# A change to a kernel

A Trainium2 kernel in raw Bass. Each change is traced through the code before it is run; then its result is given, and at the end why.

## The inputs

From the reference program:

~~~python
D_MODEL = 1024
BATCH = 1
SEQ = 512
DEPTH = 1
GRID_W = 64
CTX_LEN = 256
CTX_CHUNK = 64
N_MOD = 6
EPS = 1e-6
HG_HEADS = 8
HG_HEAD_K = 128
HG_HEAD_V = D_MODEL // HG_HEADS
HG_KEY = HG_HEADS * HG_HEAD_K
HG_VAL = HG_HEADS * HG_HEAD_V
GLA_HEADS = 4
GLA_KEY = D_MODEL // 2
GLA_VAL = D_MODEL
GLA_HEAD_K = GLA_KEY // GLA_HEADS
GLA_HEAD_V = GLA_VAL // GLA_HEADS
GLA_GATE_RANK = 16
GLA_GATE_NORMALIZER = 16.0
IN_SIZES = (HG_KEY, HG_KEY, HG_KEY, HG_VAL, HG_VAL,
            GLA_KEY, GLA_KEY, GLA_VAL, GLA_VAL, GLA_GATE_RANK, GLA_GATE_RANK,
            D_MODEL, D_MODEL)
D_IN = 3 * HG_KEY + 2 * HG_VAL + 2 * GLA_KEY + 2 * GLA_VAL + 2 * GLA_GATE_RANK + 2 * D_MODEL
PEER_HEADS = 8
PEER_N_KEYS = 128
PEER_EXPERTS = PEER_N_KEYS * PEER_N_KEYS
PEER_QUERY_DIM = 256
PEER_SUB_DIM = PEER_QUERY_DIM // 2
PEER_TOPK = 16
PEER_BLOCK = 128
DEPTH_2 = 2
N_MIXERS = 2
N_MLA = (DEPTH_2 + 1) // 2
N_SSM = DEPTH_2 // 2
MLA_HEADS = 8
QK_NOPE = 128
QK_ROPE = 64
V_DIM = 128
def setup_inputs(seed=0):
    out = dict(first_inputs(seed))
    for name, value in second_inputs(seed + 1).items():
        if name != "x":
            out[name + "_2"] = value
    return out
def setup_inputs(seed=0):
    import zlib
    import numpy as np
    out = dict(_drawn_inputs(seed))
    spreads = {}
    factors = {'ctx': 3.577,
     'c_ctx': 5.181,
     'ada_b': 3.529,
     'hgrn_norm_g': 4.296,
     'gla_gk_w': 3.053,
     'gla_gk_b': 8.0,
     'gla_norm_g': 5.169,
     'norm_ffn_g': 8.0,
     'peer_wq': 3.45,
     'peer_k1': 3.535,
     'peer_k2': 3.52,
     'peer_u': 3.854,
     'peer_v': 3.451,
     'mla_q_norm_2': 8.0,
     'mla_kv_norm_2': 8.0,
     'ssm_log_dt_2': 61.936,
     'ssm_a_re_2': 64.0,
     'ssm_a_im_2': 56.2,
     'ssm_b_re_2': 64.0,
     'ssm_b_im_2': 64.0,
     'ssm_c_re_2': 64.0,
     'ssm_c_im_2': 64.0,
     'ssm_b_glu_2': 64.0,
     'mlp_b1_2': 8.0,
     'mlp_b2_2': 6.099,
     'mod_mix_b_2': 8.0,
     'mod_ffn_b_2': 5.087,
     'ln_mix_b_2': 3.738,
     'ln_ffn_b_2': 3.894}
    for name, (base, spread) in spreads.items():
        noise = np.random.default_rng([zlib.crc32(name.encode()), seed]).standard_normal(out[name].shape)
        drawn = base * np.exp(spread * noise) if base else spread * noise
        out[name] = jnp.asarray(drawn.astype(out[name].dtype))
    for name, factor in factors.items():
        out[name] = (out[name] * factor).astype(out[name].dtype)
    return out
~~~

## The kernel

This version passes the check below. Parts that the changes do not touch are left out, as marked.

~~~python
import concourse.bass as bass
from concourse import mybir
from contextlib import ExitStack
import math
import numpy as np
F32 = mybir.dt.float32
U32 = mybir.dt.uint32
I32 = mybir.dt.int32
F32R = mybir.dt.float32r
ALU = mybir.AluOpType
ACT = mybir.ActivationFunctionType
AXX = mybir.AxisListType.X
P = 128
T = 512
TC = 256
D = 1024
KT = D // P
CH = 64
# ... lines 19 to 22 left out
HG_H, GLA_H = 8, 4
GLA_VT = 2
PEER_H, NKEY, TOPK = 8, 128, 16
TT = T // P
# ... lines 27 to 34 left out
VEC = {}
# ... lines 36 to 40 left out
MOD_TILES = 48 + 4 * 24
# ... lines 42 to 67 left out
class Phase:
    def __init__(self, nc, name):
        self.nc, self.name, self.ctx = nc, name, ExitStack()
    def __enter__(self):
        self.ctx.__enter__()
        return self
    def __exit__(self, *a):
        return self.ctx.__exit__(*a)
    def sb(self, name, shape, dt=F32):
        return self.ctx.enter_context(self.nc.sbuf_tensor(f"{self.name}_{name}", shape, dt))
    def banks(self, name, n=1):
        return self.ctx.enter_context(self.nc.psum_tensor(f"{self.name}_{name}", [P, n * 512], F32))
    def sems(self, *names):
        out = [self.nc.alloc_semaphore(f"{self.name}_{n}") for n in names]
        SPENT.extend(out)
        return out if len(out) > 1 else out[0]
    def block(self):
        return self.ctx.enter_context(self.nc.Block())
# ... lines 86 to 96 left out
    def __init__(self, nc, K, ph, d, first, tiles, R, vecs, ring=None, rows=None, prod=None):
        self.nc, self.K, self.d, self.first, self.tiles, self.vecs = nc, K, d, first, tiles, vecs
        V = len(vecs)
        self.ring = ph.sb("mod_ring", [P, R, D]) if ring is None else ring
        self.rows = ph.sb("c_rows", [P, V, D]) if rows is None else rows
        self.prod = ph.sb("mod_prod", [P, V, D]) if prod is None else prod
        self.ready = ph.sems(*[f"mod_in{i}" for i in range(R)])
# ... lines 104 to 106 left out
        for n, (row, _) in enumerate(self.vecs):
# ... lines 108 to 111 left out
        V = len(self.vecs)
# ... lines 113 to 120 left out
        V = len(self.vecs)
# ... lines 122 to 127 left out
        for u, (_, at) in enumerate(self.vecs):
# ... lines 129 to 133 left out
        V, n = len(self.vecs), self.tiles
# ... lines 135 to 137 left out
        for _, at in self.vecs:
# ... lines 139 to 142 left out
def front(nc, K, d):
    MT, BY_ROWS = 16, 6
    order = [n for pair in zip(range(BY_ROWS, 2 * BY_ROWS), range(BY_ROWS)) for n in pair] + list(range(2 * BY_ROWS, MT))
    with Phase(nc, "front") as ph:
        ring = ph.sb("ring", [P, MT, D])
# ... lines 148 to 154 left out
        rstd = ph.sb("rstd", [P, T])
# ... lines 156 to 159 left out
        ready = ph.sems(*[f"w_ready{n}" for n in range(MT)])
        c_in, vec_in, x_in0, x_in1, ctx_in, lb_in, lb_exp, sig, silu, sq_done, added, sum_done, ln_done, rstd_done, e_done, mod_done, v, g_step = ph.sems(
# ... lines 162 to 165 left out
        H = KT // 2
# ... lines 167 to 196 left out
        def _(pe):
            M = nc.tensor.matmul
            pe.wait_ge(silu, 1)
            for n in range(BY_ROWS, MT):
# ... lines 201 to 207 left out
                pe.wait_ge(ready[n], 16)
# ... lines 209 to 212 left out
        def _(act):
            A = nc.scalar.activation
            act.dma_start(K.vec[:], d["vec"]).then_inc(vec_in, 16)
# ... lines 216 to 224 left out
            def root(n):
                out, src = ((rstd[:], sums[:]), (rstd_c[:], sums_c[:, 0:TC]))[n]
                act.wait_ge(sum_done, n + 1)
                A(out, src, ACT.Ln, scale=1.0 / D, bias=EPS).then_inc(ln_done, 1)
                act.wait_ge(ln_done, n + 1)
                A(out, out, ACT.Exp, scale=-0.5).then_inc(rstd_done, 1)
            def row_sums(n):
                for u, at in enumerate((0, MOD_TILES)):
                    act.wait_ge(multiplied, 2 * n + u + 1)
                    A(prod[:, n % 2, u, :], prod[:, n % 2, u, :], ACT.Copy, accum_out=K.mod[:, at + n:at + n + 1]).then_inc(summed, 1)
# ... lines 235 to 240 left out
            for k in range(KT):
                act.wait_ge(added, max(k, 1))
                A(sq[:, k, 0:TC], K.hc[:, k, :], ACT.Square).then_inc(sq_done, 1)
# ... lines 244 to 250 left out
        def _(dve):
# ... lines 252 to 276 left out
            def multiply(n):
                dve.wait_ge(ready[n], 16)
                for u in range(2):
                    if n >= 2:
                        dve.wait_ge(summed, 2 * (n - 2) + u + 1)
                    V.tensor_tensor(prod[:, n % 2, u, :], ring[:, n, :], rows[:, u, :], ALU.mult).then_inc(multiplied, 1)
# ... lines 283 to 288 left out
            for k in range(KT):
                V.tensor_tensor(K.h[:, k, :], K.x[:, k, :], rstd[:], ALU.mult).then_inc(e_done, 1)
# ... lines 291 to 298 left out
            b, g0 = VEC["mod_b"][0], VEC["norm_mix_g"][0]
            ps = mod_ps[:, 0:2 * MT].rearrange("p (n u) -> p u n", u=2)
            for u, at in enumerate((0, MOD_TILES)):
                m, n = K.mod[:, at:at + BY_ROWS], K.mod[:, at + BY_ROWS:at + MT]
                st.do(V.tensor_tensor(m, m, K.vec[:, b:b + BY_ROWS], ALU.add))
                st.do(V.tensor_tensor(n, ps[:, u, BY_ROWS:MT], K.vec[:, b + BY_ROWS:b + MT], ALU.add))
            st.sync()
            for dst, at in ((K.gs_mix, 8), (K.gs_ctx, MOD_TILES + 8)):
                st.then(V.tensor_scalar(dst[:], K.mod[:, at:at + 8], 1.0, None, ALU.add))
# ... lines 308 to 314 stand in the diff
    WEIGHTED = [r for r in ROLES if r[0] != "z"]
    NT, NW = len(ROLES), len(WEIGHTED)
# ... lines 317 to 358 stand in the diff
        pkv = ph.banks("kv_ps", vt)
        kv = pkv[:].rearrange("p (n v) -> p n v", n=NPR)
        if hg:
            po = ph.banks("o_ps")
# ... lines 363 to 377 stand in the diff
            return H * NT + ROLES.index(r)
        def weight(H, r):
            return H * NW + WEIGHTED.index(r)
        def lat(n):
            return pg[:, n % 2 * T:(n % 2 + 1) * T]
        def con(n):
# ... lines 384 to 406 stand in the diff
            def transposes(h, i, src):
                pe.wait_ge(tr_stored, h * TRS + i)
                for b in range(NB):
                    last = nc.tensor.transpose(ptr[:, b * P:(b + 1) * P], src[:, b * P:(b + 1) * P], K.ident[:])
                    if b % 2:
                        yield
                last.then_inc(tr_done, 1)
            def values(h, u):
                pe.wait_ge(stored, role(h, f"v{u}") + 1)
                yield from transposes(h, u, v_sb[:, u, :])
            def square_sums(h):
                for u in range(vt):
                    pe.wait_ge(osq_done, h * vt + u + 1)
                    if u == 0:
                        pe.wait_ge(mask_done, 2 * h + 2)
                    last = M(psc[:], K.ones[:], (osq, rstd)[u][:], start=u == 0, stop=u == vt - 1)
                    yield
                last.then_inc(sum_done, 1)
            def scores(h, dr):
                pe.wait_ge(prep_done, 2 * h + dr + 1)
# ... lines 427 to 430 left out
                src, dst = (0, CH) if dr == 0 else (CH, 0)
# ... lines 432 to 440 left out
            def kvs(h, dr):
                pe.wait_ge(tr_stored, h * TRS + vt + dr + 1)
                if dr:
                    pe.wait_ge(state_done, 2 * h + 1)
                elif h:
                    pe.wait_ge(state_done, 2 * h)
                    if lora:
                        pe.wait_ge(y_done, h * vt)
# ... lines 449 to 457 left out
            def outputs(h):
# ... lines 459 to 461 left out
                if h:
                    pe.wait_ge(y_done, h * vt)
# ... lines 464 to 523 left out
            def product(H, r, pace):
                n, m = role(H, r), weight(H, r)
                pe.wait_ge(w_lo, m + 1)
                if n >= 2:
                    pe.wait_ge(stored, n - 1)
                end = False
                for part, (out, src) in enumerate(((lat(n), hp), (con(n), hcp))[:2 if r in WITH_CTX else 1]):
                    if part and n:
                        pe.wait_ge(stored, n)
                    for k in range(KT):
                        last = parts_product(nc, out, lambda a, k: wp[:, m % 2, a, k * P:(k + 1) * P],
                                             lambda a, k: src[:, a, k, :], (k,), k == 0, k == KT - 1)
                        if not end:
                            end = next(pace, r) == r
                last.then_inc(proj_done, 1)
                while not end:
                    end = next(pace, r) == r
            def first_products():
                pe.wait_ge(w_lo, 2)
                for k in range(KT):
                    pe.wait_ge(h_lo, k + 1)
                    for m in range(2):
                        parts_product(nc, lat(m), lambda a, k: wp[:, m, a, k * P:(k + 1) * P], lambda a, k: hp[:, a, k, :], (k,), k == 0,
                                      k == KT - 1)
                for m in range(2):
                    if m:
                        pe.wait_ge(stored, 1)
                    for k in range(KT):
                        pe.wait_ge(h_lo, KT + k + 1)
                        last = parts_product(nc, con(m), lambda a, k: wp[:, m, a, k * P:(k + 1) * P], lambda a, k: hcp[:, a, k, :], (k,),
                                             k == 0, k == KT - 1)
# ... lines 555 to 562 stand in the diff
                M(lat(n), w, gr[:, 0:T], start=True, stop=True)
# ... lines 564 to 589 stand in the diff
            st = Steps(act, a)
            def high(m):
                if m < heads * NW:
                    act.wait_ge(ready[m % R], 16 * (m // R + 1))
                    A(wp[:, m % 2, 0, :], ring[m % R], ACT.Copy).then_inc(w_hi, 1)
            def store(H, r, dst, func=ACT.Copy, done=None, **kw):
                n = role(H, r)
                act.wait_ge(proj_done, n + 1)
                if r in WITH_CTX:
                    ins = A(dst[:, T:N], con(n), func, **kw)
                    if done is not None:
                        ins.then_inc(done, 1)
                A(dst[:, 0:T], lat(n), func, **kw).then_inc(stored, 1)
                if r in WEIGHTED:
                    high(weight(H, r) + 2)
            def forget(H, dr):
                if H:
                    act.wait_ge(dif_done, 2 * H - 1 + dr)
                store(H, f"f{dr}", lg[:, dr, :], ACT.Sigmoid, sig_done)
            def log_forget(H, dr):
                act.wait_ge(key_done, 2 * H + dr + 1)
                A(lg[:, dr, :], lg[:, dr, :], ACT.Ln).then_inc(ln_done, 1)
            def low_rank(H, dr):
                if H:
                    act.wait_ge(dif_done, 2 * H - 1 + dr)
                at = VEC["gk_b"][0] + dr * GLA_H + H
                store(H, f"z{dr}", lg[:, dr, :], ACT.Identity, sig_done, bias=K.vec[:, at:at + 1])
            def log_sigmoid(H, dr):
                act.wait_ge(z_min, 2 * H + dr + 1)
                st.then(A(na[:], na[:], ACT.Exp))
                A(na[:], na[:], ACT.Ln, bias=1.0).then_inc(ln_done, 1)
            def exps(H, dr):
                act.wait_ge(dif_done, 2 * H + dr + 1)
                A(e_q[:, dr, :], e_k[:, dr, :], ACT.Exp, scale=scan_scale).then_inc(z_exp, 1)
                A(e_kd[:, dr, :], e_kd[:, dr, :], ACT.Exp, scale=scan_scale)
                A(e_x[:, dr, :], e_x[:, dr, :], ACT.Exp, scale=scan_scale)
                act.wait_ge(z_exp, 2 * H + dr + 1)
                A(e_k[:, dr, :], e_k[:, dr, :], ACT.Exp, scale=-scan_scale).then_inc(exp_done, 1)
            def query_decay(h):
                act.wait_ge(dif_done, 2 * h + 2)
                if h:
                    act.wait_ge(state_done, 2 * h)
                    act.wait_ge(o_done, h * vt)
# ... lines 633 to 637 left out
            def evict_values(h, u):
                act.wait_ge(tr_done, h * TRS + u + 1)
                A(vtok[:, :, u, :], ptr[:, 0:N].rearrange("p (b v) -> p b v", b=NB), ACT.Copy).then_inc(tr_stored, 1)
            def evict_keys(h, dr):
                act.wait_ge(tr_done, h * TRS + vt + dr + 1)
                A(ktok[:, dr].rearrange("p b v -> p (b v)"), ptr[:, 0:N], ACT.Copy).then_inc(tr_stored, 1)
            def squares(h):
                for u in range(vt):
                    act.wait_ge(o_done, h * vt + u + 1)
                    if u == 0 and h:
                        act.wait_ge(y_done, h * vt)
                    A((osq, rstd)[u][:], o_ps[u][:, 0:T], ACT.Square).then_inc(osq_done, 1)
            def root(h):
                act.wait_ge(sum_done, h + 1)
                A(rstd[:], psc[:], ACT.Ln, scale=1.0 / (P * vt), bias=EPS).then_inc(sum_read, 1)
                act.wait_ge(sum_read, h + 1)
                A(rstd[:], rstd[:], ACT.Exp, scale=-0.5).then_inc(rstd_done, 1)
            def gates(h):
                act.wait_ge(stored, role(h, f"g{vt - 1}") + 1)
                if h:
                    act.wait_ge(y_done, h * vt)
                A(sgate[:], g_sb[:], ACT.Sigmoid).then_inc(sg_done, 1)
            if hg:
                high(0)
                for src, dst in ((K.h, hp), (K.hc, hcp)):
                    for k in range(KT):
                        act.wait_ge(h_full, (0 if dst is hp else KT) + k + 1)
# ... lines 665 to 678 stand in the diff
                g = it - 2 if it >= 2 else None
                if lora and H is not None:
                    low_rank(H, 0)
                    low_rank(H, 1)
                if h is not None:
                    evict_values(h, 0)
                if lora and H is not None:
                    log_sigmoid(H, 0)
                if g is not None:
                    root(g)
                if lora and H is not None:
                    log_sigmoid(H, 1)
# ... lines 691 to 698 stand in the diff
                        gates(h)
                    if H is not None:
                        forget(H, 1)
                        log_forget(H, 0)
                        log_forget(H, 1)
                        if H:
                            act.wait_ge(q_ready, H)
# ... lines 706 to 711 stand in the diff
                        exps(H, 1)
                        if H:
                            act.wait_ge(sg_ready, H)
                        store(H, "g0", g_sb[:, 0, :])
                else:
                    if H is not None:
                        if H:
                            act.wait_ge(prep_done, 2 * H)
                        store(H, "k", key[:, 0, :])
# ... lines 721 to 723 left out
                    if H is not None:
                        if H:
                            act.wait_ge(q_ready, H)
                        store(H, "q", q_sb[:], scale=P ** -0.5)
                    if h is not None:
                        evict_keys(h, 0)
                    if H is not None:
                        store(H, "v0", v_sb[:, 0, :])
                        exps(H, 0)
                    if h is not None:
                        evict_keys(h, 1)
                    if H is not None:
                        store(H, "v1", v_sb[:, 1, :])
                        exps(H, 1)
                        if H:
                            act.wait_ge(sg_ready, H)
                        for u in range(vt):
# ... lines 741 to 746 stand in the diff
            st = Steps(dve, v)
            def forget(H, dr):
                dve.wait_ge(sig_done, 2 * H + dr + 1)
                dve.wait_ge(stored, role(H, f"f{dr}") + 1)
                col = H + dr * HG_H
                st.then(V.tensor_scalar(lg[:, dr, :], lg[:, dr, :], K.oml[:, col:col + 1], K.lb[:, col:col + 1], ALU.mult, ALU.add))
                V.tensor_scalar(key[:, dr, :], lg[:, dr, :], -1.0, 1.0, ALU.mult, ALU.add).then_inc(key_done, 1)
            def low_rank(H, dr):
                dve.wait_ge(sig_done, 2 * H + dr + 1)
                dve.wait_ge(stored, role(H, f"z{dr}") + 1)
                V.scalar_tensor_tensor(out=na[:], in0=lg[:, dr, :], scalar=-1.0, in1=lg[:, dr, :], op0=ALU.mult,
                                       op1=ALU.min).then_inc(z_min, 1)
                dve.wait_ge(ln_done, 2 * H + dr + 1)
                st.then(V.scalar_tensor_tensor(out=lg[:, dr, :], in0=lg[:, dr, :], scalar=0.0, in1=na[:], op0=ALU.min, op1=ALU.subtract))
            def differences(H, dr):
                if hg:
                    dve.wait_ge(ln_done, 2 * H + dr + 1)
                if H:
                    dve.wait_ge(tr_done, (H - 1) * TRS + vt + dr + 1)
# ... lines 766 to 776 left out
                src, dst = ((0, CH), (CH, 0))[dr]
# ... lines 778 to 789 left out
            def products(H, dr):
                dve.wait_ge(exp_done, 2 * H + dr + 1)
                k = key[:, dr if hg else 0, :]
                if lora:
                    dve.wait_ge(stored, role(H, "k") + 1)
                src, dst = ((0, CH), (CH, 0))[dr]
# ... lines 796 to 801 left out
                dve.wait_ge(stored, role(H, "q") + 1)
# ... lines 803 to 805 left out
            def query_decay(h):
                dve.wait_ge(q_exp, h + 1)
                V.tensor_tensor(q_dec[:], q_dec[:], q_sb[:].unsqueeze(1).to_broadcast([P, 2, T]), ALU.mult).then_inc(q_ready, 1)
            def mask(h, dr):
                dve.wait_ge(s_done, 2 * h + dr + 1)
                V.copy_predicated(score[:, dr, :].rearrange("p (n c) -> p n c", n=NPR),
                                  K.triu[:, dr].unsqueeze(1).to_broadcast([P, NPR, PR]),
                                  psc[:].rearrange("p (n c) -> p n c", n=NPR)).then_inc(mask_done, 1)
# ... lines 814 to 825 left out
            def gates(h):
                dve.wait_ge(sg_done, h + 1)
                V.tensor_tensor(sgate[:], sgate[:], g_sb[:], ALU.mult).then_inc(sg_ready, 1)
            def finish(h):
                dve.wait_ge(rstd_done, h + 1)
                for u in range(vt):
# ... lines 832 to 835 left out
                    V.tensor_tensor(y[:, h * vt + u, :], osq[:], sgate[:, u, :], ALU.mult).then_inc(y_done, 1)
                    dve.wait_ge(y_done, h * vt + u + 1)
            if hg:
                def modulated(n):
                    src, gain, shift = ((K.h, K.gs_mix, 0), (K.hc, K.gs_ctx, MOD_TILES))[n // KT]
                    k = n % KT
                    V.tensor_scalar(src[:, k, :], src[:, k, :], gain[:, k:k + 1], K.mod[:, shift + k:shift + k + 1], ALU.mult,
                                    ALU.add).then_inc(h_full, 1)
                def first_low(m):
                    dve.wait_ge(w_hi, m + 1)
                    V.tensor_tensor(wp[:, m, 1, :], ring[m], wp[:, m, 0, :].bitcast(F32), ALU.subtract).then_inc(w_lo, 1)
                modulated(0)
                for n in range(2 * KT):
                    src, dst = ((K.h, hp), (K.hc, hcp))[n // KT]
                    k = n % KT
                    if n + 1 < 2 * KT:
                        modulated(n + 1)
                    if n < 2:
# ... lines 854 to 862 stand in the diff
                h = it - 1 if 0 < it <= heads else None
                g = it - 2 if it >= 2 else None
                if lora and H is not None:
                    low_rank(H, 0)
                if g is not None:
                    finish(g)
                if lora and H is not None:
                    low_rank(H, 1)
                if h is not None:
# ... lines 872 to 877 stand in the diff
                        gates(h)
                        states(h, 0)
                    if H is not None:
                        forget(H, 1)
                        differences(H, 0)
                    if h is not None:
                        mask(h, 1)
# ... lines 885 to 906 left out
def mix_out(nc, K, d, yp, merged, merged_lo, merged_hi, ring):
    SIG, BRANCH, WO = (0, 2 * KT), (KT, 3 * KT), 4 * KT
    TILES, BANKS, AHEAD, SPARE = 5 * KT, 6, 3, 28
    with Phase(nc, "mix_out") as ph:
        raw, ready = K.out_slots.raw, K.out_slots.ready
        R = WeightSlots.R
        wp = ph.sb("w_parts", [P, 4, 2, KT * P], F32R)
# ... lines 914 to 919 left out
        M = Modulation(nc, K, ph, d, 16, 4 * KT, 3, [(0, 16)])
        MR = 3
        (x_in, w_hi, w_lo, used, y_hi, y_lo, sig_done, gated, product_done, m_full, m_hi, m_lo, x_done, sq_done, sq_added, sum_done,
         a) = ph.sems(
# ... lines 924 to 948 left out
        def _(sp):
            K.out_slots.load_first(sp, source)
            for n in range(R, TILES):
                sp.wait_ge(w_lo, n - R + 1)
                sp.dma_start(raw[:, n % R, :], source(n)).then_inc(ready[n % R], 16)
# ... lines 954 to 960 left out
        def _(g):
            G = nc.gpsimd
            g.dma_start(M.rows[:, 0, :], d["c_rows"][0].partition_broadcast(P)).then_inc(M.rows_in, 16)
            for s in range(MR):
                g.dma_start(M.ring[:, s, :], d["w_mod"][16 + s]).then_inc(M.ready[s], 16)
            M.start_mul(g, G)
            for n in range(M.tiles):
                M.multiply(g, G, n, n % MR, 16 * (n // MR))
                if n + MR < M.tiles:
                    g.wait_ge(M.multiplied, n + 1)
                    g.dma_start(M.ring[:, n % MR, :], d["w_mod"][16 + n + MR]).then_inc(M.ready[n % MR], 16)
            st = M.finish(g, G)
            g1 = VEC["norm_ffn_g"][0]
# ... lines 974 to 1016 left out
        def _(act):
            A = nc.scalar.activation
            st = Steps(act, a)
            def high(n):
                if n >= TILES:
                    return
                act.wait_ge(ready[n % R], 16 * (n // R + 1))
                if n >= 4:
                    act.wait_ge(used, n - 3)
                A(wp[:, n % 4, 0, :], raw[:, n % R, :], ACT.Copy).then_inc(w_hi, 1)
# ... lines 1027 to 1143 left out
def parts_product(nc, out, w, x, ks, start, stop, wait=None):
    for k in ks:
        if wait is not None:
            wait(k)
        for n, (a, b) in enumerate(((0, 0), (0, 1), (1, 0))):
            last = nc.tensor.matmul(out, w(a, k), x(b, k), start=start and k == ks[0] and n == 0,
                                    stop=stop and k == ks[-1] and n == 2)
    return last
class WeightSlots:
    R = 4
    def __init__(self, nc, stack, name):
        self.raw = stack.enter_context(nc.sbuf_tensor(name, [P, self.R, KT * P], F32))
        self.ready = [nc.alloc_semaphore(f"{name}_ready{i}") for i in range(self.R)]
# ... lines 1157 to 1168 left out
class PeerRing:
    R = 4
    def __init__(self, nc, raw, d):
        self.d, self.raw = d, raw
        self.ready = [nc.alloc_semaphore(f"peer_raw_in{i}") for i in range(self.R)]
# ... lines 1174 to 1188 left out
def peer(nc, K, d, ring, hp):
    NK, G, R = TOPK, 8, PeerRing.R
# ... lines 1191 to 1199 left out
    with Phase(nc, "peer") as ph:
        ph.sb("h_parts_memory", [P, 2, KT, T], F32R)
        ph.sb("parts_gap", [P, FEW])
        wp = ph.sb("w_parts", [P, 2, 2, KT * P], F32R)
# ... lines 1204 to 1229 left out
        flat = slab[:].rearrange("p i t -> p (i t)")
# ... lines 1231 to 1235 left out
        q_sb = part(2, T).rearrange("p (s t) -> p s t", s=2)
# ... lines 1237 to 1253 left out
        MG = 3
        M = Modulation(nc, K, ph, d, 48, 4 * 24, MG, [(2, 48)],
                       ring=flat[:, 2 * quarter:2 * quarter + MG * D].rearrange("p (s t) -> p s t", s=MG),
                       rows=flat[:, 3 * quarter:3 * quarter + D].rearrange("p (s t) -> p s t", s=1),
                       prod=flat[:, 3 * quarter + D:3 * quarter + 2 * D].rearrange("p (s t) -> p s t", s=1))
        banks = ph.banks("banks", 8)
# ... lines 1260 to 1269 left out
        e_done, h_hi, h_full, h_lo = ph.sems("e_done", "h_hi", "h_full", "h_lo")
# ... lines 1271 to 1280 left out
        stored = ph.sems(*[f"act_stored{i}" for i in range(4)])
# ... lines 1282 to 1523 left out
        def _(act):
            A = nc.scalar.activation
            def high(p):
                act.wait_ge(ring.ready[p % R], 16 * (p // R + 1))
                if p >= 2:
                    act.wait_ge(used, p - 1)
                A(wp[:, p % 2, 0, :], ring.raw[:, p % R, :], ACT.Copy).then_inc(w_hi, 1)
# ... lines 1531 to 1805 left out
def ffn(nc, K, d, l, hp, out=None, S=None):
# ... lines 1807 to 1823 left out
    with Phase(nc, f"ffn{l}") as ph:
        raw, ready = K.slots.raw, K.slots.ready
        R = WeightSlots.R
        base = K.slots.loaded // R
        wp = ph.sb("w_parts", [P, 4, 2, KT * P], F32R)
# ... lines 1829 to 1834 left out
        rstd = ph.sb("rstd", [P, T])
# ... lines 1836 to 1843 left out
        (w_hi, w_lo, used, src_hi, src_lo, act_read, dve_read, hid, scaled, small, g) = ph.sems(
            "w_hi", "w_lo", "tile_used", "src_hi", "src_lo", "act_read", "dve_read", "hidden_lo", "x_scaled", "small", "g")
# ... lines 1846 to 1849 left out
        stored = ph.sems("stored")
# ... lines 1851 to 2014 left out
        def _(act):
            A = nc.scalar.activation
            st = Steps(act, a)
            def high(m):
                if m >= TILES:
                    return
                act.wait_ge(ready[m % R], 16 * (base + m // R + 1))
                if m >= 4:
                    act.wait_ge(used, m - 3)
                A(wp[:, m % 4, 0, :], raw[:, m % R, :], ACT.Copy).then_inc(w_hi, 1)
# ... lines 2025 to 2387 left out
    K.slots.ahead = not last_ln
# ... lines 2389 to 2397 left out
        st.then(V.scalar_tensor_tensor(out=ang, in0=n, scalar=-c, in1=ang, op0=ALU.mult, op1=ALU.add))
# ... lines 2399 to 2401 left out
    st.then(V.scalar_tensor_tensor(out=out, in0=n, scalar=-TWO_PI, in1=out, op0=ALU.mult, op1=ALU.add))
    st.then(V.tensor_scalar(out, out, PI_IN, -PI_IN, ALU.min, ALU.max))
QN = 192 ** -0.5
def mla(nc, K, d, hp):
    H, U, W = 8, 8 * TT, 2 * 256 + 128 + 128
    ZT = 5
    with Phase(nc, "mla") as ph:
# ... lines 2409 to 2418 left out
        rstd = ph.sb("rstd", [P, 2, T])
        latent = ph.sb("latent", [P, 3, 2, T], F32R)
        wts = ph.sb("wts", [P, 2, W])
        wp = ph.sb("w_parts", [P, 2, 2, W], F32R)
# ... lines 2423 to 2425 left out
        vt = ph.sb("vt", [P, 2, TT, P])
# ... lines 2427 to 2431 left out
        banks = ph.banks("banks", 8)
# ... lines 2433 to 2438 left out
        (wt_hi, wt_lo, p_done, q_stored, qp_stored, s_done, masked, max_done, exp_done, prob_done, t_done, t_stored, o_done, o_hi, o_stored) = ph.sems(
            "wt_hi", "wt_lo", "proj_done", "proj_stored", "qpe_stored", "score_done", "masked", "max_done", "exp_done", "prob_done",
            "trans_done", "trans_stored", "out_done", "out_hi", "out_stored")
# ... lines 2442 to 2585 left out
        def _(act):
# ... lines 2587 to 2603 left out
            def store(h, p):
                act.wait_ge(p_done, 4 * h + p + 1)
                src = piece(h, p)
# ... lines 2607 to 2760 left out
    K.slots.ahead = True
# ... lines 2762 to 2782 left out
def ssm_table_memory(nc, stack):
    def table(name, shape):
        return stack.enter_context(nc.sbuf_tensor(name, shape, F32))
# ... lines 2786 to 2795 left out
def ssm_scan(nc, K, d, S, u, g):
    with Phase(nc, "scan") as ph:
# ... lines 2798 to 2812 left out
        (zeroed, b_staged, c_staged, bt_done, bt_stored, w_done, w_read, rot_done, rotated, y_done, yb_done, g_done, v, gp) = ph.sems(
            "zeroed", "b_staged", "c_staged", "bt_done", "bt_stored", "w_done", "w_read", "rot_done", "rotated_back", "y_done",
            "yb_done", "gelu_done", "v", "g")
# ... lines 2816 to 2970 left out
        def _(dve):
# ... lines 2972 to 2985 left out
            def scan(i):
# ... lines 2987 to 3044 left out
class Consts:
    pass
def build(nc, d, out):
    SPENT.clear()
    with ExitStack() as ctx:
        K = Consts()
        K.nc = nc
        def keep(stack, name, shape, dt=F32):
            return stack.enter_context(nc.sbuf_tensor(name, shape, dt))
        with ExitStack() as alias:
            keep(alias, "x_alias", [P, KT, T])
            keep(alias, "lb_alias", [P, 16])
            merged_hi = keep(alias, "merged_hi", [P, KT, T], F32R)
        K.x = keep(ctx, "x", [P, KT, T])
        K.lb = keep(ctx, "lb", [P, 16])
        K.h = keep(ctx, "h", [P, KT, T])
        K.vec = keep(ctx, "vec", [P, NVEC])
        K.mod = keep(ctx, "modv", [P, MOD_TILES + 16])
        K.ops = keep(ctx, "ops", [P, 4, 16])
        K.gs_mix = keep(ctx, "gs_mix", [P, KT])
        K.gs_ctx = keep(ctx, "gs_ctx", [P, KT])
        K.gs_ffn = keep(ctx, "gs_ffn", [P, KT])
        K.ones = keep(ctx, "ones", [P, P])
        K.ident = keep(ctx, "ident", [P, P])
        K.oml = keep(ctx, "oml", [P, 16])
        with ExitStack() as alias:
            K.slots = WeightSlots(nc, alias, "slots")
            peer_hp = keep(alias, "peer_h_parts", [P, 2, KT, T], F32R)
        K.win_in = [nc.alloc_semaphore(f"mla_win_in{s}") for s in range(WeightSlots.R)]
        with ExitStack() as mix:
            y_hg, y_gla = K.h, K.x
            K.hp = keep(mix, "h_parts", [P, 2, KT, T], F32R)
            with ExitStack() as scan:
                K.hcp = keep(scan, "hc_parts", [P, 2, KT, TC], F32R)
# ... lines 3079 to 3092 stand in the diff
            with ExitStack() as alias:
                merged_lo = keep(alias, "merged_lo", [P, KT, T], F32R)
            merged = keep(mix, "merged", [P, KT, T])
            yp = keep(mix, "y_parts", [P, 2, KT, T], F32R)
            mix_out(nc, K, d, yp, merged, merged_lo, merged_hi, ring)
        keep(ctx, "slots_memory", [P, WeightSlots.R, KT * P])
        peer(nc, K, d, ring, peer_hp)
        recycle(nc)
        with nc.sbuf_tensor("h_parts0", [P, 2, KT, T], F32R) as hp:
            mla(nc, K, d, hp)
        with ExitStack() as tables:
            S = ssm_table_memory(nc, tables)
            keep(tables, "parts_gap", [P, 112])
            ffn(nc, K, d, 0, hp, S=S)
            ssm_scan(nc, K, d, S, K.h, K.h)
        recycle(nc)
        with nc.sbuf_tensor("h_parts1", [P, 2, KT, T], F32R) as hp:
            ffn(nc, K, d, 1, hp, out)
# ... lines 3111 to 3115 left out
def lay_out(inp):
# ... lines 3117 to 3142 left out
    hq, ff, fb, hi, hg, gq, gk, gv, gg, _, _, mh, mg = [wi[:, at[i]:at[i + 1]] for i in range(13)]
# ... lines 3144 to 3166 left out
~~~

## The check

Each version is built for the chip and then run in the instruction-level simulator with its race detector on. The run must end, and the outputs must be finite and agree with the reference within bounds. A version can fail by a data race, a semaphore race, a deadlock, NaN or inf, wrong values, a read of memory that it has not written, or a refusal by the build. The simulator fills memory that was never written with NaN and refuses most reads of bytes that still belong to an earlier tile.

## Change 1, to the kernel above

~~~diff
--- before.py
+++ after.py
@@ -308,7 +308,45 @@
                 st.then(V.tensor_tensor(dst[:], dst[:], K.vec[:, g0:g0 + KT], ALU.mult))
 PR = 2 * CH
 NPR = T // PR
-def heads_phase(nc, K, d, name, w_dram, heads, vt, gate_norm, y, scan_scale, lora=False):
+def heads_memory(ph, hg, vt):
+    N = T + TC
+    m = Consts()
+    if not hg:
+        m.ring = ph.sb("ring", [P, 3, KT * P])
+    m.wp = ph.sb("w_parts", [P, 2, 2, KT * P], F32R)
+    m.lg = ph.sb("log_gate", [P, 2, N])
+    m.key = ph.sb("key", [P, 2 if hg else 1, N])
+    m.q_sb = ph.sb("q", [P, T])
+    m.v_sb = ph.sb("v", [P, vt, N])
+    m.g_sb = ph.sb("g", [P, vt, T])
+    m.sgate = ph.sb("sgate", [P, vt, T])
+    m.cum = ph.sb("cum", [P, 2, N])
+    m.e_q = ph.sb("e_q", [P, 2, T])
+    m.e_k = ph.sb("e_k", [P, 2, T])
+    m.e_kd = ph.sb("e_kd", [P, 2, N])
+    m.e_x = ph.sb("e_x", [P, 2, T])
+    m.q_dec = ph.sb("q_dec", [P, 2, T])
+    m.e_last = ph.sb("e_last", [P, 2, NPR])
+    m.vtok = ph.sb("vtok", [P, N // P, vt, P])
+    m.ktok = ph.sb("ktok", [P, 2, N // P, P])
+    m.score = ph.sb("score", [P, 2, T])
+    if not hg:
+        with ExitStack() as alias:
+            m.wgr = alias.enter_context(ph.nc.sbuf_tensor("gla_wgr", [P, KT * 32], F32))
+            m.wgp = alias.enter_context(ph.nc.sbuf_tensor("gla_wgr_parts", [P, 2, KT * 32], F32R))
+    m.state = ph.sb("state", [P, 2, NPR, vt * P])
+    m.osq = ph.sb("osq", [P, T])
+    m.rstd = ph.sb("rstd", [P, T])
+    if not hg:
+        m.na = ph.sb("na", [P, N])
+        m.gw = ph.sb("gw", [32, 2, T])
+        m.gr = ph.sb("gr", [32, N])
+        m.ready = ph.sems(*[f"w_ready{i}" for i in range(3)])
+        m.w_hi, m.w_lo, m.proj_done = ph.sems("w_hi", "w_lo", "proj_done")
+        m.gr_in, m.gr_hi, m.gr_lo, m.gr_done, m.gr_stored, m.zeroed = ph.sems(
+            "gr_in", "gr_hi", "gr_lo", "gr_done", "gr_stored", "zeroed")
+    return m
+def heads_phase(nc, K, d, name, w_dram, heads, vt, gate_norm, y, scan_scale, lora=False, early=None, nxt=None):
     hg = not lora
     ROLES = ("f0", "f1", "q", "v0", "g0") if hg else ("z0", "z1", "k", "q", "v0", "v1", "g0", "g1")
     WITH_CTX = ("f0", "f1", "z0", "z1", "k", "v0", "v1")
@@ -317,42 +355,19 @@
     N = T + TC
     NB = N // P
     with Phase(nc, name) as ph:
+        M_ = early if early is not None else heads_memory(ph, hg, vt)
+        R = 4 if hg else 3
         if hg:
-            R = 4
             ring4 = K.x[:].rearrange("p (r a) t -> p r (a t)", r=R)
             ring = [ring4[:, s, :] for s in range(R)]
         else:
-            R = 3
-            ring_sb = ph.sb("ring", [P, R, KT * P])
-            ring = [ring_sb[:, s, :] for s in range(R)]
+            ring = [M_.ring[:, s, :] for s in range(R)]
         hp, hcp = K.hp, K.hcp
-        wp = ph.sb("w_parts", [P, 2, 2, KT * P], F32R)
-        lg = ph.sb("log_gate", [P, 2, N])
-        key = ph.sb("key", [P, 2 if hg else 1, N])
-        q_sb = ph.sb("q", [P, T])
-        v_sb = ph.sb("v", [P, vt, N])
-        g_sb = ph.sb("g", [P, vt, T])
-        sgate = ph.sb("sgate", [P, vt, T])
-        cum = ph.sb("cum", [P, 2, N])
-        e_q = ph.sb("e_q", [P, 2, T])
-        e_k = ph.sb("e_k", [P, 2, T])
-        e_kd = ph.sb("e_kd", [P, 2, N])
-        e_x = ph.sb("e_x", [P, 2, T])
-        q_dec = ph.sb("q_dec", [P, 2, T])
-        e_last = ph.sb("e_last", [P, 2, NPR])
-        vtok = ph.sb("vtok", [P, NB, vt, P])
-        ktok = ph.sb("ktok", [P, 2, NB, P])
-        score = ph.sb("score", [P, 2, T])
-        state = ph.sb("state", [P, 2, NPR, vt * P])
-        osq = ph.sb("osq", [P, T])
-        rstd = ph.sb("rstd", [P, T])
+        wp, lg, key, q_sb, v_sb, g_sb, sgate, cum = M_.wp, M_.lg, M_.key, M_.q_sb, M_.v_sb, M_.g_sb, M_.sgate, M_.cum
+        e_q, e_k, e_kd, e_x, q_dec, e_last = M_.e_q, M_.e_k, M_.e_kd, M_.e_x, M_.q_dec, M_.e_last
+        vtok, ktok, score, state, osq, rstd = M_.vtok, M_.ktok, M_.score, M_.state, M_.osq, M_.rstd
         if lora:
-            na = ph.sb("na", [P, N])
-            gw = ph.sb("gw", [32, 2, T])
-            gr = ph.sb("gr", [32, N])
-            flat = state[:].rearrange("p d n v -> p (d n v)")
-            wgr = flat[:, 0:KT * 32]
-            wgp = wp[:, 1, :, 0:KT * 32]
+            na, gw, gr = M_.na, M_.gw, M_.gr
         pg = ph.banks("proj_ps", 3)
         ptr = ph.banks("trans_ps", 2)
         psc = ph.banks("score_ps")
@@ -363,15 +378,15 @@
             o_ps = [po]
         else:
             o_ps = [pkv[:, u * T:(u + 1) * T] for u in range(vt)]
-        ready = K.hg_ready if hg else ph.sems(*[f"w_ready{i}" for i in range(R)])
-        (w_hi, w_lo, proj_done, stored, sig_done, key_done, ln_done, z_min, z_exp, dif_done, exp_done, prep_done, tr_done, tr_stored,
+        ready = K.hg_ready if hg else early.ready
+        (stored, sig_done, key_done, ln_done, z_min, z_exp, dif_done, exp_done, prep_done, tr_done, tr_stored,
          s_done, mask_done, kv_done, state_done, q_exp, q_ready, o_done, osq_done, sum_done, sum_read, rstd_done, sg_done, sg_ready,
          y_done, v, a) = ph.sems(
-            "w_hi", "w_lo", "proj_done", "proj_stored", "sig_done", "key_done", "log_done", "z_min", "z_exp", "dif_done", "exp_done",
+            "proj_stored", "sig_done", "key_done", "log_done", "z_min", "z_exp", "dif_done", "exp_done",
             "prep_done", "trans_done", "trans_stored", "scores_done", "mask_done", "kv_done", "state_done", "q_exp", "q_ready", "o_done",
             "osq_done", "sum_done", "sum_read", "rstd_done", "sgate_sig", "sgate_ready", "y_done", "v", "a")
-        h_full, h_hi, h_lo, gr_in, gr_hi, gr_lo, gr_done, gr_stored, zeroed = ph.sems(
-            "h_full", "h_hi", "h_lo", "gr_in", "gr_hi", "gr_lo", "gr_done", "gr_stored", "zeroed")
+        h_full, h_hi, h_lo = ph.sems("h_full", "h_hi", "h_lo")
+        w_hi, w_lo, proj_done = (early.w_hi, early.w_lo, early.proj_done) if lora else ph.sems("w_hi", "w_lo", "proj_done")
         block = ph.block()
         TRS = vt + 2
         def role(H, r):
@@ -384,23 +399,31 @@
             return pg[:, 2 * T + n % 2 * TC:2 * T + (n % 2 + 1) * TC]
         @block.sync
         def _(sp):
-            if lora:
-                sp.wait_ge(zeroed, 1)
-                sp.dma_start(wgr.rearrange("p (k m) -> p k m", k=KT), d["w_gr"].rearrange("(k p) m -> p k m", p=P)).then_inc(gr_in, 16)
-                for dr in range(2):
-                    sp.dma_start(gw[16 * dr:16 * dr + 16, dr, :], d["gk_w"][dr]).then_inc(gr_in, 16)
-            for m in range(R if hg else 0, heads * NW):
+            for m in range(R if hg else 2, heads * NW):
                 if m >= R:
                     sp.wait_ge(w_lo, m - R + 1)
                 sp.dma_start(ring[m % R], w_dram[m]).then_inc(ready[m % R], 16)
+            if nxt is not None:
+                sp.wait_ge(nxt.zeroed, 1)
+                sp.dma_start(nxt.wgr[:].rearrange("p (k m) -> p k m", k=KT), d["w_gr"].rearrange("(k p) m -> p k m", p=P)).then_inc(nxt.gr_in, 16)
+                for dr in range(2):
+                    sp.dma_start(nxt.gw[16 * dr:16 * dr + 16, dr, :], d["gk_w"][dr]).then_inc(nxt.gr_in, 16)
+                sp.wait_ge(h_lo, 2 * KT)
+                for m in range(2):
+                    sp.dma_start(nxt.ring[:, m, :], d["w_gla"][m]).then_inc(nxt.ready[m], 16)
         @block.gpsimd
         def _(g):
-            if lora:
-                nc.gpsimd.memset(gw[:], 0.0).then_inc(zeroed, 1)
-            for m in range(2 if hg else 0, heads * NW):
+            if nxt is not None:
+                nc.gpsimd.memset(nxt.gw[:], 0.0).then_inc(nxt.zeroed, 1)
+            for m in range(2, heads * NW):
                 g.wait_ge(w_hi, m + 1)
                 nc.gpsimd.tensor_tensor(wp[:, m % 2, 1, :], ring[m % R], wp[:, m % 2, 0, :].bitcast(F32),
                                         ALU.subtract).then_inc(w_lo, 1)
+            if nxt is not None:
+                for m in range(2):
+                    g.wait_ge(nxt.w_hi, m + 1)
+                    nc.gpsimd.tensor_tensor(nxt.wp[:, m, 1, :], nxt.ring[:, m, :], nxt.wp[:, m, 0, :].bitcast(F32),
+                                            ALU.subtract).then_inc(nxt.w_lo, 1)
         @block.tensor
         def _(pe):
             M = nc.tensor.matmul
@@ -555,8 +578,6 @@
                     last.then_inc(proj_done, 1)
             def low_rank(H, dr):
                 n = role(H, f"z{dr}")
-                if H == 0 and dr == 0:
-                    pe.wait_ge(gr_stored, 1)
                 if n >= 2:
                     pe.wait_ge(stored, n - 1)
                 w = gw[:, dr, H * P:(H + 1) * P]
@@ -564,26 +585,44 @@
                 if n:
                     pe.wait_ge(stored, n)
                 M(con(n), w, gr[:, T:N], start=True, stop=True).then_inc(proj_done, 1)
-            if lora:
-                pe.wait_ge(gr_lo, 1)
+            def next_ranks():
+                pe.wait_ge(nxt.gr_lo, 1)
+                pe.wait_ge(stored, heads * NT)
                 for out, src in ((pg[0:32, 0:T], hp), (pg[0:32, 2 * T:2 * T + TC], hcp)):
-                    last = parts_product(nc, out, lambda a, k: wgp[:, a, k * 32:(k + 1) * 32], lambda a, k: src[:, a, k, :],
-                                         range(KT), True, True)
-                last.then_inc(gr_done, 1)
+                    for k in range(KT):
+                        last = parts_product(nc, out, lambda a, k: nxt.wgp[:, a, k * 32:(k + 1) * 32], lambda a, k: src[:, a, k, :],
+                                             (k,), k == 0, k == KT - 1)
+                        if k < KT - 1 or src is hp:
+                            yield
+                last.then_inc(nxt.gr_done, 1)
+            def next_gates():
+                pe.wait_ge(nxt.gr_stored, 1)
+                for dr in range(2):
+                    w = nxt.gw[:, dr, 0:P]
+                    M(lat(dr), w, nxt.gr[:, 0:T], start=True, stop=True)
+                    M(con(dr), w, nxt.gr[:, T:N], start=True, stop=True).then_inc(nxt.proj_done, 1)
             for it in range(heads + 2):
                 H = it if it < heads else None
                 h = it - 1 if 0 < it <= heads else None
                 pace = beside(it - 2 if it >= 2 else None, h)
                 if H is not None:
-                    if lora:
+                    if lora and H:
                         low_rank(H, 0)
                         low_rank(H, 1)
                     if hg and H == 0:
                         first_products()
                     for r in WEIGHTED[2 if hg and H == 0 else 0:]:
                         product(H, r, pace)
-                for _ in pace:
+                fill = next_ranks() if nxt is not None and it == heads else iter(())
+                begun = False
+                for r in pace:
+                    begun = begun or r == "f0"
+                    if begun:
+                        next(fill, None)
+                for _ in fill:
                     pass
+                if nxt is not None and it == heads + 1:
+                    next_gates()
         @block.scalar
         def _(act):
             A = nc.scalar.activation
@@ -665,14 +704,11 @@
                         A(dst[:, 0, k, :], src[:, k, :], ACT.Copy).then_inc(h_hi, 1)
                         if k == 0 and dst is hp:
                             high(1)
-            else:
-                high(0)
-                act.wait_ge(gr_in, 48)
-                A(wgp[:, 0, :], wgr, ACT.Copy).then_inc(gr_hi, 1)
-                act.wait_ge(gr_done, 1)
-                A(gr[:, T:N], pg[0:32, 2 * T:2 * T + TC], ACT.Copy)
-                A(gr[:, 0:T], pg[0:32, 0:T], ACT.Copy).then_inc(gr_stored, 1)
-                high(1)
+            def next_high(m):
+                act.wait_ge(nxt.ready[m], 16)
+                act.wait_ge(stored, heads * NT)
+                act.wait_ge(dif_done, 2 * heads)
+                A(nxt.wp[:, m, 0, :], nxt.ring[:, m, :], ACT.Copy).then_inc(nxt.w_hi, 1)
             for it in range(heads + 2):
                 H = it if it < heads else None
                 h = it - 1 if 0 < it <= heads else None
@@ -691,8 +727,13 @@
                 if h is not None:
                     query_decay(h)
                 if hg:
+                    if h == heads - 1:
+                        act.wait_ge(nxt.gr_in, 48)
+                        A(nxt.wgp[:, 0, :], nxt.wgr[:], ACT.Copy).then_inc(nxt.gr_hi, 1)
                     if h is not None:
                         evict_keys(h, 0)
+                    if h == heads - 1:
+                        next_high(0)
                     if H is not None:
                         forget(H, 0)
                     if h is not None:
@@ -706,6 +747,8 @@
                         store(H, "q", q_sb[:], scale=P ** -0.5)
                     if h is not None:
                         evict_keys(h, 1)
+                    if h == heads - 1:
+                        next_high(1)
                     if H is not None:
                         exps(H, 0)
                         store(H, "v0", v_sb[:, 0, :])
@@ -741,6 +784,10 @@
                             store(H, f"g{u}", g_sb[:, u, :])
                 if h is not None:
                     squares(h)
+                if hg and h == heads - 1:
+                    act.wait_ge(nxt.gr_done, 1)
+                    A(nxt.gr[:, T:N], pg[0:32, 2 * T:2 * T + TC], ACT.Copy)
+                    A(nxt.gr[:, 0:T], pg[0:32, 0:T], ACT.Copy).then_inc(nxt.gr_stored, 1)
         @block.vector
         def _(dve):
             V = nc.vector
@@ -854,9 +901,6 @@
                         first_low(n)
                     dve.wait_ge(h_hi, n + 1)
                     V.tensor_tensor(dst[:, 1, k, :], src[:, k, :], dst[:, 0, k, :].bitcast(F32), ALU.subtract).then_inc(h_lo, 1)
-            else:
-                dve.wait_ge(gr_hi, 1)
-                V.tensor_tensor(wgp[:, 1, :], wgr, wgp[:, 0, :].bitcast(F32), ALU.subtract).then_inc(gr_lo, 1)
             st.then(V.memset(score[:], 0.0))
             for it in range(heads + 2):
                 H = it if it < heads else None
@@ -872,6 +916,9 @@
                     query_decay(h)
                     mask(h, 0)
                 if hg:
+                    if h == heads - 1:
+                        dve.wait_ge(nxt.gr_hi, 1)
+                        V.tensor_tensor(nxt.wgp[:, 1, :], nxt.wgr[:], nxt.wgp[:, 0, :].bitcast(F32), ALU.subtract).then_inc(nxt.gr_lo, 1)
                     if H is not None:
                         forget(H, 0)
                     if h is not None:
@@ -3079,14 +3126,16 @@
                 K.segf = keep(scan, "segf", [P, T + TC])
                 K.triu = keep(scan, "triu", [P, 2, PR], U32)
                 g0, g1 = VEC["hgrn_norm_g"][0], VEC["gla_norm_g"][0]
+                with Phase(nc, "gla") as alias:
+                    early = heads_memory(alias, False, GLA_VT)
                 with ExitStack() as first:
                     K.hc = keep(first, "hc", [P, KT, TC])
                     K.tri = keep(first, "tri", [P, 2, PR])
                     K.hg_ready = [nc.alloc_semaphore(f"hgrn_w_ready{m}") for m in range(4)]
                     SPENT.extend(K.hg_ready)
                     front(nc, K, d)
-                    heads_phase(nc, K, d, "hgrn", d["w_hg"], HG_H, 1, K.vec[:, g0:g0 + 1], y_hg, 1.0)
-                heads_phase(nc, K, d, "gla", d["w_gla"], GLA_H, GLA_VT, K.vec[:, g1:g1 + 2], y_gla, 1.0 / 16.0, True)
+                    heads_phase(nc, K, d, "hgrn", d["w_hg"], HG_H, 1, K.vec[:, g0:g0 + 1], y_hg, 1.0, nxt=early)
+                heads_phase(nc, K, d, "gla", d["w_gla"], GLA_H, GLA_VT, K.vec[:, g1:g1 + 2], y_gla, 1.0 / 16.0, True, early)
             recycle(nc)
             ring = PeerRing(nc, K.slots.raw, d)
             K.out_slots = WeightSlots(nc, mix, "out_slots")
~~~

### Trace

1. Hunks in order.
- `heads_memory` gathers the SBUF allocations; for GLA it adds separate `wgr`/`wgp` under `state`, plus semaphores for the early work.
- The heads_phase head takes `M_` from `early` or allocates it; `w_hi, w_lo, proj_done` come from `early` for GLA.
- SP and GpSimd: hgrn loads GLA's `gw`, `wgr` and ring slots 0 and 1, and makes low parts 0 and 1. GLA's SP and GpSimd loops start at m=2.
- PE: `next_ranks` (PSUM `pg` banks 0 and 2) and `next_gates` (banks 0, 1, 2) run in hgrn; GLA skips `low_rank` for H=0.
- ACT: `next_high`, the `wgp` high part and the `gr` copies move into hgrn at it=8.
- DVE: the `wgp` low part moves likewise.
- build: `early` is allocated ahead of `hc` and released before it.

2. Address map, in bytes from the point after `triu`. GLA: ring 0–12288, wp 12288–28672, lg to 34816, key to 37888, q to 39936, v to 46080, g to 50176, sgate to 54272, cum to 60416, e_q to 64512, e_k to 68608, e_kd to 74752, e_x to 78848, q_dec to 82944, e_last to 82976, vtok to 89120, ktok to 95264, score to 99360. Then wgr to 100384, wgp to 102432 (both inside state, 99360–107552), osq to 109600, rstd to 111648, na to 114720, gw to 118816, gr to 121888.
Hgrn: hc 0–8192, tri to 9216, wp to 25600, lg to 31744, key to 37888, q to 39936, v to 43008, g to 45056, sgate to 47104, cum to 53248, e_q to 57344, e_k to 61440, e_kd to 67584, e_x to 71680, q_dec to 75776, e_last to 75808, vtok to 78880, ktok to 85024, score to 89120, state to 93216, osq to 95264, rstd to 97312.
The GLA peak is unchanged, since `wgr` and `wgp` share state's bytes. `wgr`, `wgp`, `gw` and `gr` all lie above 97312, clear of everything live in hgrn. Only ring and wp overlap it.

3. Ring slots 0 and 1 cover 0–8192, exactly `hc`; `tri` is untouched. Could the DMA overwrite `hc` while it is still read? SP does `sp.wait_ge(h_lo, 2 * KT)`. The sixteenth `h_lo` comes from DVE's last `dst[:, 1, k, :]` subtraction, itself behind `h_hi` 16, ACT's last read of `hc`; `modulated` precedes it on DVE. Products read `hcp`, not `hc`. The wait covers every printed reader.

4. `nxt.wp` spans 12288–28672: hgrn's wp from 12288 and lg direction 0 (25600–28672). Slot 1's low part is exactly that lg half. Is either still live when written? `next_high` waits `stored` ≥ heads*NT = 40. The last `store` (head 7, g0) had waited `proj_done` 40, so PE has read all of hgrn's wp, and no `high(m)` remains for m ≥ 32. It also waits `dif_done` ≥ 16. The existing writer of lg, `forget`, reuses lg behind `dif_done` 2H-1+dr, so lg is dead after both directions of head 7. key starts at 31744, outside. GpSimd's low writes wait `nxt.w_hi` m+1, so they inherit these waits, and the ring DMA's arrival through `nxt.ready`. No overlap race here.

5. Counts across the phases. hgrn leaves nxt.w_hi=2, w_lo=2, ready[0]=ready[1]=16, proj_done=2. In GLA: SP m=2 fills slot 2 with no wait (ready[2]=16); m=3 waits w_lo 1, slot 0, ready[0]=32, and `high(3)` waits 16*(3//3+1)=32. GpSimd at m=2 waits w_hi 3, which `high(2)`, called from the store of k (weight 0), supplies. Product k waits w_lo 1, product q w_lo 2, both already there. The last trip, m=27, slot 0, waits w_lo 25 and gives ready[0]=160; `high(27)` asks 16*10. All agree.

6. Low-rank input order. `gw` is memset by GpSimd, SP waits `zeroed` 1, then three DMAs add 16 each to `gr_in`. ACT waits 48, meaning all three are complete, which is the full count the Trainium skill's DMA page demands. ACT writes `wgp` high, DVE waits `gr_hi`, PE waits `gr_lo`. Thus `gw` and `wgr` also reach PE and DVE through those edges. Both `wgp` halves are written before PE reads them.

7. PSUM. `next_ranks` waits `stored` 40, so ACT has read bank 0, 1 and 2 data for the last time. Split calls: k=0 gives start at n=0 only, k=7 stop at n=2 only; the group in bank 0 finishes before bank 2's begins, while the interleaved pace work goes to banks of other tensors. `gr_done` follows the last; the Trainium skill's TensorE page says matmuls complete in program order, so bank 0 is complete too. ACT copies con then lat, with `gr_stored` on the second, and ACT is strict FIFO. `next_gates` waits `gr_stored`, then writes lat(0), con(0), lat(1), con(1). con(1) opens with start=True in con(0)'s bank: the PSUM page says that clears bits, not data, and con(0) is a finished single matmul. No reader overlaps.

8. GLA reads these results through its own `pg`. Hgrn uses 3+2+1+1+1 banks, GLA 3+2+1+2; `proj_ps` is first in both, so the same banks. ACT's `low_rank(0,0)` waits proj_done 1 and `low_rank(0,1)` waits 2: already met. PE's product k (n=2) waits stored 1 for lat(0) and stored 2 for con(0), so bank 2 is not rewritten before both con reads.

9. Deadlock at it=8 (h=7, g=6)? PE inside `next_ranks` waits `gr_lo`. That needs DVE to pass `finish(6)`, `query_decay(7)` and `mask(7,0)`, and ACT to pass `evict_values(7,0)`, `root(6)` and `query_decay(7)`. PE must therefore have issued values(7), square_sums(6) and scores(7,0) before the first `next(fill, None)`. The fill starts only once pace has yielded "f0". The body of `beside` is left out, so whether scores(7,0) precedes that marker is not seen. DVE does mask(h,0) before forget(H,0), consistent with scores(h,0) in the f0 section, but not proof. `stored` 40 was reached by ACT in it=7. After that, `squares(7)` needs o_done 8 from the pace, which does not depend on `gr_stored`; ACT's `gr_done` wait is satisfied once `fill` has run to its end, which the trailing `for _ in fill` makes sure of. ACT's `next_high` needs SP, whose waits are on counts from before it=8, and the `stored` 40 and DVE's `dif_done` 16 of it=7. No cycle appears in the printed lines.

10. Build legality. Names: "gla_..." SBUF names and semaphores occur once, since heads_phase takes `early` and allocates only the others. `Consts` is defined by call time. GpSimd touches SBUF only. `nxt.wgp` and `nxt.wp` are F32R as their predecessors were. GLA allocates no SBUF in its own Phase, so nothing lands on the released addresses during the GLA phase. Semaphores total fewer than before, because hgrn drops its unused gr_* ones.

11. Weighing. No certain fault is found. The riskiest access is GpSimd's write of `nxt.wp` slot 1 low over hgrn's lg direction 0, closed by `act.wait_ge(dif_done, 2 * heads)`. The remaining doubt is the placement of "f0" in the unseen `beside`, which would give a hang. The forecast is that the version passes.

Verdict before the run: it passes the check (chance of passing: 82 in 100).

### Result

The version read memory that it had not written, or went out of bounds.

~~~text
RuntimeError: Attempt to read data for psum tensor gla_proj_ps (id: 9) accessed memory that's potentially conflicting with
  - hgrn_proj_ps (line 79, 
~~~

## Why change 1 failed

Another version passed the same check. Against the failing version:

~~~diff
--- before.py
+++ after.py
@@ -368,7 +368,7 @@
         vtok, ktok, score, state, osq, rstd = M_.vtok, M_.ktok, M_.score, M_.state, M_.osq, M_.rstd
         if lora:
             na, gw, gr = M_.na, M_.gw, M_.gr
-        pg = ph.banks("proj_ps", 3)
+        pg = K.heads_ps
         ptr = ph.banks("trans_ps", 2)
         psc = ph.banks("score_ps")
         pkv = ph.banks("kv_ps", vt)
@@ -3123,6 +3123,7 @@
             K.hp = keep(mix, "h_parts", [P, 2, KT, T], F32R)
             with ExitStack() as scan:
                 K.hcp = keep(scan, "hc_parts", [P, 2, KT, TC], F32R)
+                K.heads_ps = scan.enter_context(nc.psum_tensor("heads_proj_ps", [P, 3 * T], F32))
                 K.segf = keep(scan, "segf", [P, T + TC])
                 K.triu = keep(scan, "triu", [P, 2, PR], U32)
                 g0, g1 = VEC["hgrn_norm_g"][0], VEC["gla_norm_g"][0]
~~~

The message says that a read of `gla_proj_ps` met bytes still belonging to `hgrn_proj_ps`. In the hgrn phase `next_gates` writes the head-0 products through that phase's handle, `M(lat(dr), w, nxt.gr[:, 0:T], ...)` and `M(con(dr), ...)`, incrementing `nxt.proj_done`. The GLA phase opens its own tensor with `pg = ph.banks("proj_ps", 3)`, and `if lora and H:` skips its head-0 `low_rank`. ACT's `low_rank(0, 0)` finds `proj_done` 1 already met and reads `con(0)`, likely the refused read, through a tensor handle that nothing has written. The deciding rule is in the stated check and the message: most reads, through a later tile, of bytes that still belong to an earlier tile are refused.

The repair allocates `K.heads_ps` once, 3*T = 1536 fp32, three banks, and both phases use `pg = K.heads_ps`, so writer and reader share one tensor. That removes the reliance on two allocations coinciding; it is a cure.

A chip knows no tensors. The message shows the ranges overlap, and `proj_ps` is the first PSUM request in both phases, so the addresses are likely equal. The PSUM page says nothing resets PSUM data within a process, and `proj_done` orders matmul before read. Only the checker objects, if the placement is as inferred; no chip was run.

The trace in hindsight. Step 8 held the fault and closed it: "`proj_ps` is first in both, so the same banks." Equal addresses were taken as enough, though the check refuses most reads of bytes that still belong to an earlier tile. `banks` names each tensor `f"{self.name}_{name}"`, so hgrn and GLA hold two tensors, and with `if lora and H:` no GLA instruction writes `gla_proj_ps` before ACT's first read, since product k itself waits for `stored` 1. Step 7's "No reader overlaps" looked only inside hgrn.

Other slips change nothing. Step 5's last trip m=27 does not exist: GLA has 6 weighted roles and 4 heads, so the last is m=23, slot 2, with `ready[2]` = 128 and `high(23)` asking 16*8. Step 4's "m ≥ 32" should be 40, from 8 heads of 5. Slot 1's low part, 24576–28672, is not "exactly" the lg half: its first 1024 bytes are hgrn's wp, covered by the `stored` wait.

The hang doubt of step 9 did not show in the simulator: the passing version keeps those lines.

To carry over. When work moves to an earlier phase but its result is read in a later one, check that writer and reader use the same tensor handle, PSUM included; matching addresses and semaphore counts do not satisfy this checker.
